# A change to a kernel

A Trainium2 kernel in Tile for eight cores. Each change is traced through the code before it is run; then its result is given, and at the end why.

## The inputs

From the reference program:

~~~python
D_MODEL = 1024
BATCH = 1
SEQ = 512
DEPTH = 2
GRID_W = 64
CTX_LEN = 256
N_MIXERS = 2
N_A_LAYERS = (DEPTH + N_MIXERS - 1) // N_MIXERS
N_B_LAYERS = DEPTH // N_MIXERS
DN_ALPHA = (2.0 * DEPTH) ** 0.25
DN_BETA = (8.0 * DEPTH) ** -0.25
LN_EPS = 1e-5
CHUNK = 128
ROWS_PER_CHUNK = CHUNK // GRID_W
A_WIDTH = D_MODEL
A_HEADS = 8
A_GROUP = A_WIDTH // A_HEADS
GLA_HEADS = 4
GLA_DK = D_MODEL // 2 // GLA_HEADS
GLA_DV = D_MODEL // GLA_HEADS
GLA_QK = GLA_HEADS * GLA_DK
GLA_V = GLA_HEADS * GLA_DV
GLA_GATE_RANK = 16
GLA_TAU = 16.0
GLA_CHUNK = 64
GLA_IN = 2 * GLA_QK + 2 * GLA_V + 2 * GLA_GATE_RANK
PEER_HEADS = 8
PEER_NKEYS = 128
PEER_EXPERTS = PEER_NKEYS * PEER_NKEYS
PEER_QDIM = 128
PEER_HALF = PEER_QDIM // 2
PEER_TOPK = 16
PEER_BLOCK = 128
kernel_name = "hybrid_chunkmlp_gla_peer_prefix_dit"
_drawn_inputs = setup_float32
def setup_float32(seed: int = 0) -> dict:
    key = jax.random.key(0)
    ks = jax.random.split(key, 24)
    f32 = jnp.float32
    def nrm(k, shape, s):
        return jax.random.normal(k, shape, f32) * s
    d = D_MODEL
    return {
        "x": nrm(ks[0], (BATCH, SEQ, d), 1.0),
        "c": nrm(ks[1], (BATCH, d), 1.0),
        "ctx": nrm(ks[2], (BATCH, CTX_LEN, d), 1.0),
        "c_ctx": nrm(ks[3], (d,), 1.0),
        "w_mod": nrm(ks[4], (DEPTH, d, 6 * d), 0.5 * d ** -0.5),
        "b_mod": nrm(ks[5], (DEPTH, 6 * d), 0.01),
        "ln_g": 1.0 + nrm(ks[6], (DEPTH, 2, d), 0.01),
        "ln_b": nrm(ks[7], (DEPTH, 2, d), 0.01),
        "a_w_in": nrm(ks[8], (N_A_LAYERS, d, 2 * A_WIDTH), d ** -0.5),
        "a_norm_g": 1.0 + nrm(ks[9], (N_A_LAYERS, A_WIDTH), 0.01),
        "a_norm_b": nrm(ks[10], (N_A_LAYERS, A_WIDTH), 0.01),
        "a_w_s": nrm(ks[11], (N_A_LAYERS, A_HEADS, CHUNK, CHUNK), CHUNK ** -0.5),
        "a_b_s": 1.0 + nrm(ks[12], (N_A_LAYERS, A_HEADS, CHUNK), 0.01),
        "a_w_out": nrm(ks[13], (N_A_LAYERS, A_WIDTH, d), DN_BETA * A_WIDTH ** -0.5),
        "b_w_in": nrm(ks[14], (N_B_LAYERS, d, GLA_IN), d ** -0.5),
        "b_w_gate": nrm(ks[15], (N_B_LAYERS, 2, GLA_GATE_RANK, GLA_QK), GLA_GATE_RANK ** -0.5),
        "b_gate_bias": nrm(ks[16], (N_B_LAYERS, 2, GLA_QK), 0.01),
        "b_gn_g": 1.0 + nrm(ks[17], (N_B_LAYERS, GLA_V), 0.01),
        "b_w_out": nrm(ks[18], (N_B_LAYERS, GLA_V, d), DN_BETA * GLA_V ** -0.5),
        "p_w_q": nrm(ks[19], (DEPTH, d, PEER_HEADS * PEER_QDIM), d ** -0.5),
        "p_keys": nrm(ks[20], (DEPTH, 2, PEER_NKEYS, PEER_HALF), PEER_HALF ** -0.5),
        "p_u": nrm(ks[21], (DEPTH, PEER_EXPERTS, d), d ** -0.5),
        "p_v": nrm(ks[22], (DEPTH, PEER_EXPERTS, d), DN_BETA),
    }
def setup_float32(seed=0):
    import zlib
    import numpy as np
    out = dict(_drawn_inputs(seed))
    spreads = {}
    factors = {'ctx': 6.189,
     'c_ctx': 8.0,
     'b_mod': 4.544,
     'a_norm_g': 37.309,
     'a_norm_b': 40.541,
     'a_b_s': 42.475,
     'b_w_gate': 3.952,
     'b_gate_bias': 8.0,
     'b_gn_g': 64.0}
    for name, (base, spread) in spreads.items():
        noise = np.random.default_rng([zlib.crc32(name.encode()), seed]).standard_normal(out[name].shape)
        drawn = base * np.exp(spread * noise) if base else spread * noise
        out[name] = __import__('jax').numpy.asarray(drawn.astype(out[name].dtype))
    for name, factor in factors.items():
        out[name] = (out[name] * factor).astype(out[name].dtype)
    return out
def setup_inputs():
    return {k: jnp.asarray(v).astype(jnp.bfloat16) for k, v in setup_float32(0).items()}
~~~

## The kernel

This version passes the check below. Parts that the changes do not touch are left out, as marked.

~~~python
import math
from concourse import mybir, bass
AF = mybir.ActivationFunctionType
OP = mybir.AluOpType
BF = mybir.dt.bfloat16
F32 = mybir.dt.float32
I32 = mybir.dt.int32
U16 = mybir.dt.uint16
GROUPS = [list(range(8))]
ALPHA = 4.0 ** 0.25
EPS = 1e-5
ALL8 = ("core_a", "core_b", "hbm")
# ... lines 13 to 25 left out
class K:
    def __init__(self, tc, ins, outs):
        self.tc, self.nc, self.ins, self.out = tc, tc.nc, ins, outs[0]
# ... lines 29 to 33 left out
    def xreduce(self, out, in_, pattern, stream=None):
        with self.tc.collective(replica_groups=GROUPS, shared_outs=[out], shared_ins=[in_], sems=1, stream=stream) as cc:
            (recv,) = cc.sems
            inc = cc.remote_dma_broadcast_einops(out, in_, remote_sem=recv, reduce=pattern, op=OP.add)
            cc.wait_inc(recv, inc, acquire=[out], acquire_for_writing=[in_])
    def big(self, dt=F32, n=1024):
        return self.psb.tile([128, n], dt, name="big", tag="big")
    def sm(self, dt=F32):
        return self.pss.tile([128, 512 if dt == F32 else 1024], dt, name="sm", tag="sm")
    def after(self, dst, src):
        self.nc.gpsimd.tensor_copy(dst, src)
    def consts(self, tp):
        nc, cp = self.nc, self.cp
# ... lines 47 to 54 left out
        self.idf = cp.tile([128, 128], F32, name="idf")
        nc.vector.tensor_scalar(self.idf[:], iof[:], pf[:], None, OP.is_equal)
        self.idb = cp.tile([128, 128], BF, name="idb")
# ... lines 58 to 62 left out
        same = tp.tile([128, 128], F32, name="same")
        nc.vector.tensor_scalar(same[:], iof[:], 64.0, jc[:], OP.is_ge, OP.is_equal)
        self.gmask = cp.tile([128, 2, 128], F32, name="gmask")
# ... lines 66 to 83 left out
        self.sel = cp.tile([4, 2], F32, name="sel")
        nc.vector.tensor_copy(self.sel[:, 1:2], par[:])
# ... lines 86 to 96 stand in the diff
        nc.vector.tensor_copy(self.sc4[:, :, 0:2], sc[:])
# ... lines 98 to 115 stand in the diff
        wm = self.modp.tile([128, 8, 768], BF, name="wm", tag="wm", bufs=1)
        for k in range(0, 8, 4):
            self.nc.sync.dma_start(out=wm[:, k:k + 4, :], in_=self.ins["w_mod"][l, k * 128:(k + 4) * 128, :].rearrange("(k p) c -> p k c", p=128))
        return wm
    def mod_layer(self, l, wm):
        nc = self.nc
        ps = self.sm()
        for i in range(6):
            for k in range(8):
                nc.tensor.matmul(ps[:, 4 * i:4 * i + 4], lhsT=wm[:, k, i * 128:(i + 1) * 128], rhs=self.sc4[:, k, :], start=k == 0, stop=k == 7)
        pm = self.modp.tile([128, 6, 4], F32, name=f"pm{l}")
# ... lines 127 to 148 stand in the diff
        B = self.cp.tile([128, 8, 2], F32, name=name + "B")
        g = self.lng(l, j).unsqueeze(2).to_broadcast([128, 8, 2])
        b = self.lnb(l, j).unsqueeze(2).to_broadcast([128, 8, 2])
        nc.vector.scalar_tensor_tensor(G[:], s, 1.0, g, OP.add, OP.mult)
        nc.vector.scalar_tensor_tensor(B[:], s, 1.0, b, OP.add, OP.mult)
        nc.vector.tensor_add(B[:], B[:], sh)
        return G, B
# ... lines 156 to 172 stand in the diff
        nc.scalar.dma_start(out=kn[:], in_=self.ins["p_keys"][l].rearrange("h k d -> k h d"))
        ps = self.sm(BF)
        nc.tensor.transpose(ps[:, 0:128], kn[:].rearrange("p a b -> p (a b)"), self.idb[:])
        if l == 1:
            kb = self.cp.tile([128, 128], BF, name="kb1")
            nc.vector.tensor_copy(kb[:], ps[:, 0:128])
            return kb
        kb = self.cp.tile([128, 256], BF, name=f"kb{l}")
        nc.vector.memset(kb[:], 0.0)
        nc.vector.tensor_copy(kb[0:64, 0:128], ps[0:64, 0:128])
        nc.vector.tensor_copy(kb[64:128, 128:256], ps[64:128, 0:128])
        return kb
# ... lines 185 to 200 left out
    def ln_core(self, y, n, r0, r1, sfx=""):
        nc = self.nc
        T = r1 - r0
# ... lines 204 to 230 left out
    def to_hT(self, n, r0, r1, G, B, ps, hi, lo, h32):
        nc = self.nc
        T = r1 - r0
# ... lines 234 to 252 left out
    def chunk_mlp(self, pool):
        nc, ins = self.nc, self.ins
        xn = pool.tile([128, 6, 1024], BF, name="xn")
        nc.sync.dma_start(out=xn[:, 0:4], in_=ins["x"][0].rearrange("(t p) d -> p t d", p=128))
        nc.sync.dma_start(out=xn[:, 4:6], in_=ins["ctx"][0].rearrange("(t p) d -> p t d", p=128))
# ... lines 258 to 265 stand in the diff
            for k in range(8):
# ... lines 267 to 272 stand in the diff
        nc.tensor.transpose(psw[:, 0:128], ws[:], self.idb[:])
# ... lines 274 to 277 left out
        psr = self.sm()
# ... lines 279 to 285 left out
        s1 = pool.tile([128, 8, 2], F32, name="s1p")
# ... lines 287 to 289 left out
        nc.vector.tensor_sub(shs[:, :, 2:4], sh, shs[:, :, 0:2])
# ... lines 291 to 303 stand in the diff
        bu = pool.tile([128, 4], F32, name="bu")
# ... lines 305 to 307 left out
        psv = self.sm()
# ... lines 309 to 327 left out
        for g, (a, b) in enumerate(((0, 512), (512, 768))):
            ps = self.sm()
            for k in range(8):
                nc.tensor.matmul(ps[:, 0:b - a], lhsT=whi[g][:, k, 0:128], rhs=xT[:, k, a:b], start=k == 0, stop=False)
                nc.tensor.matmul(ps[:, 0:b - a], lhsT=wlo[g][:, k, 0:128], rhs=xT[:, k, a:b], start=False, stop=k == 7)
            nc.scalar.activation(ug[:, a:b], ps[:, 0:b - a], AF.Gelu_apprx_tanh, bias=bus[:, g:g + 1])
# ... lines 334 to 352 stand in the diff
                o = ps[:, (t - a) * 128:(t - a + 1) * 128]
# ... lines 354 to 361 left out
        for o, w, a in ((0, 64, 0), (64, 32, 512)):
            sv = us[:, a:a + 8 * w].rearrange("p (s t) -> p s t", t=w)
            nc.scalar.copy(uss[:, :, 0, o:o + w], sv)
# ... lines 365 to 390 stand in the diff
            self.after(V[0:1, q * 4, 0:1], gate)
            self.nc.sync.dma_start(out=V[:, q * 4:(q + 1) * 4, :], in_=self.ins["p_v"][l, q * 512:(q + 1) * 512, :].rearrange("(e p) d -> p e d", p=128))
        return V
    def peer(self, l, n, lr, T, pool, wp):
        nc, ins = self.nc, self.ins
        hl = pool.tile([128, 2, 8, T], BF, name="hhl", tag="P", bufs=2)
        h32 = pool.tile([128, 8, T], F32, name="h32", tag="P", bufs=2)
        hi, lo = hl[:, 0], hl[:, 1]
        self.to_hT(n, 0, T, *self.GB2[l], self.big() if T > 64 else self.sm(), hi, lo, h32[:])
# ... lines 400 to 405 stand in the diff
            o = psq[:, (h // 4) * 512 + (h % 4) * T:(h // 4) * 512 + (h % 4) * T + T]
# ... lines 407 to 410 left out
        qhl = pool.tile([128, 2, 2, 4 * T], BF, name="qhl", tag="Wr", bufs=2)
        qhi, qlo = qhl[:, 0], qhl[:, 1]
# ... lines 413 to 418 stand in the diff
            for hp in range(4):
                ps = self.sm()
# ... lines 421 to 437 left out
        else:
            Q, H = 128, 4
            sE = wp.tile([128, 8, 128], F32, name="sE", tag="Ws", bufs=2)
            for hp in range(2):
                ps = self.sm()
                for i in range(4):
                    h = hp * 4 + i
                    sl = slice((h % 4) * T, (h % 4) * T + T)
                    for f in range(2):
                        pr = slice(f * 64, f * 64 + 64)
# ... lines 448 to 459 left out
            for f in range(2):
                for hh in range(2):
                    eng = nc.scalar.copy if f else nc.vector.tensor_copy
                    eng(v1[hh * 64:hh * 64 + 64, :, f, :], vs[f * 64:f * 64 + 64, hh * 4:hh * 4 + 4, :])
        idi = wp.tile([Q, H, 2, 16], I32, name="idi")
        nc.vector.tensor_scalar(idi[:], v1[:].bitcast(I32), 127, None, OP.bitwise_and)
# ... lines 466 to 471 stand in the diff
            off = 0
# ... lines 473 to 519 left out
        nc.vector.tensor_scalar(un[:, 2], p16i, 0x7FFF, None, OP.bitwise_and)
# ... lines 521 to 526 stand in the diff
                nc.tensor.transpose(pst[:, i * 128:i * 128 + T], ub[:, i, :], self.idb[0:T, 0:T])
            else:
                for hh in range(2):
                    pr = slice(hh * 64, hh * 64 + 64)
# ... lines 531 to 533 left out
        NG = T // 16
        order = [4, 5, 0, 1, 2, 3][6 - NG:] if NG == 6 else list(range(NG))
        wr4 = self.tabp.tile([128, 4, 8, 256], BF, name="wq", tag="wq", bufs=1)
        Wr = {g: wr4[:, g] for g in range(4)}
        for g in order:
            if g >= 4:
                w = pool.tile([128, 8, 256], BF, name="Wr", tag="Wr", bufs=2)
                Wr[g] = w[:]
            Ws = wp.tile([128, 8, 16, 16], BF, name="Ws", tag="Ws", bufs=2)
            for t8 in range(2):
# ... lines 544 to 550 left out
                for t4 in range(2):
                    ps = self.sm()
                    for tt in range(4):
                        nc.tensor.matmul(ps[:, tt * 128:(tt + 1) * 128], lhsT=B[:, :, t4 * 4 + tt], rhs=A[:, :, t4 * 4 + tt], start=True, stop=True)
# ... lines 555 to 588 stand in the diff
                nc.vector.tensor_mul(pt[:, cs], ps[:, cs], self.g2[l][g // 4][:, cs])
            self.xreduce(red[g * 16:(g + 1) * 16, :], pt[:], "R (S j) f -> S j f", stream="red")
    def load_gla(self, gp):
        nc, ins = self.nc, self.ins
# ... lines 593 to 605 left out
        self.gnh = gp.tile([128, 1], F32, name="gnh")
        nc.gpsimd.tensor_scalar(self.gnh[:], self.vc[:, 66:67], 0.5, None, OP.mult)
    def gla_front(self, n, r0, r1, he, hi, stream):
        self.to_hT(n, r0, r1, *self.GB1, self.sm(), hi, None, None)
        self.xchg(he, hi.rearrange("p k t -> p (k t)"), stream=stream, repeat="R p f -> S p R f")
# ... lines 611 to 624 stand in the diff
            for t in range(2):
                nc.tensor.matmul(ps[:, t * 256:(t + 1) * 256], lhsT=glT[0:49, (t2 * 2 + t) * 128:(t2 * 2 + t + 1) * 128],
                                 rhs=self.wgate[:], start=True, stop=True)
            nc.scalar.activation(sp[:, t2 * 2:t2 * 2 + 2].rearrange("p t d c -> p (t d c)"), ps[:], AF.Softplus, scale=-1.0)
        return sp
    def decays(self, NT, sp, gp, nm):
        nc = self.nc
        n = NT // 64
        ps = self.sm()
        for d in range(2):
            for t in range(NT // 128):
                nc.tensor.matmul(ps[:, d * n + 2 * t:d * n + 2 * t + 2], lhsT=sp[:, t, d, :], rhs=self.csel[:], start=True, stop=True)
        dec = gp.tile([128, 2, n], F32, name="dec" + nm)
        nc.scalar.activation(dec[:].rearrange("p d n -> p (d n)"), ps[:, 0:2 * n], AF.Exp, scale=-1.0 / 16)
        return dec
    def tokmajor(self, src, n, dst):
        nc = self.nc
        ps = self.sm(BF)
        for t in range(n):
            nc.tensor.transpose(ps[:, t * 128:(t + 1) * 128], src[:, t * 128:(t + 1) * 128], self.idb[:])
        nc.vector.tensor_copy(dst.rearrange("p n c -> p (n c)"), ps[:, 0:n * 128])
# ... lines 646 to 652 stand in the diff
        nc.vector.tensor_copy(kf[:], ps[:, 0:256])
        ps = self.sm()
# ... lines 655 to 660 stand in the diff
        for d in range(2):
            for t in range(2):
                nc.tensor.matmul(ps[:, (d * 2 + t) * 128:(d * 2 + t + 1) * 128], lhsT=sp[:, t, d, :], rhs=self.gmex[:, d, :], start=True, stop=True)
        E = gp.tile([128, 2, 256], F32, name="Ec")
        nc.scalar.activation(E[:].rearrange("p d t -> p (d t)"), ps[:], AF.Exp, scale=-1.0 / 16)
        dec = self.decays(256, sp, gp, "c")
        ken = gp.tile([128, 2, 256], BF, name="kenc")
# ... lines 668 to 673 stand in the diff
                c = i if d == 0 else 3 - i
                pr = slice((c % 2) * 64, (c % 2) * 64 + 64)
                ps = self.sm()
                nc.tensor.matmul(ps[:, 0:128], lhsT=ket[pr, d * 2 + c // 2, :], rhs=vt[pr, c // 2, :], start=True, stop=True)
                if i == 0:
                    nc.vector.tensor_copy(self.S[d][:], ps[:, 0:128])
                else:
                    nc.vector.scalar_tensor_tensor(self.S[d][:], self.S[d][:], dec[:, d, c:c + 1], ps[:, 0:128], OP.mult, OP.add)
# ... lines 682 to 765 stand in the diff
        nc.scalar.activation(sq[:], oc[:], AF.Square)
        psv = self.sm()
# ... lines 768 to 773 stand in the diff
        nc.vector.tensor_tensor(yr[:], oc[:], ve[:].rearrange("p (h t) -> p h t", t=64).unsqueeze(2).to_broadcast([128, 4, 2, 64]), OP.mult)
        ps = self.big()
        for j in range(2):
# ... lines 777 to 782 stand in the diff
            nc.vector.tensor_mul(y[0:64, cs], ps[0:64, cs], self.g1[1][:, cs])
            nc.vector.scalar_tensor_tensor(y[0:64, cs], xres[0:64, cs], ALPHA, y[0:64, cs], OP.mult, OP.add)
        return y
    def run(self):
        tc, nc, ins = self.tc, self.nc, self.ins
        self.pid = nc.sync.partition_id()
        self.head = nc.sync.snap(self.pid // 2)
        self.g1, self.g2 = [None, None], [None, None]
        def stage(name, side=None):
            return tc.alloc_tile_pool(name=name, bufs=1, side=side, reuse_waits="tile")
        def wq_load(l, gate):
            self.wq = self.tabp.tile([128, 8, 1024], BF, name="wq", tag="wq", bufs=1)
            self.after(self.wq[0:1, 0, 0:1], gate)
# ... lines 796 to 818 stand in the diff
            G, Wr, red, V = self.peer(0, n, lr, 96, pool, wp)
            wp.release()
# ... lines 821 to 846 stand in the diff
            pool.release()
            gp.release()
# ... lines 849 to 855 stand in the diff
            fo = pool.tile([64, 1024], BF, name="fo")
            nc.vector.tensor_mul(n[0:64, :], n[0:64, :], lr[0:64, 0, :])
            nc.vector.tensor_add(fo[:], n[0:64, :], lr[0:64, 1, :])
            fr = pool.tile([64, 8, 1024], BF, name="G", tag="G")
# ... lines 860 to 865 left out
~~~

## The check

Each version is built for the chip and then run in the instruction-level simulator with its race detector on. The run must end, and the outputs must be finite and agree with the reference within bounds. A version can fail by a data race, a semaphore race, a deadlock, NaN or inf, wrong values, a read of memory that it has not written, or a refusal by the build. The simulator fills memory that was never written with NaN and refuses most reads of bytes that still belong to an earlier tile. Tile gives a tile its slot at its first write; tiles of one tag take their slots in the order in which the code first writes them, while other ready work may be reordered; a deadlock over slots is found when the kernel is built.

## Change 1, to the kernel above

~~~diff
--- before.py
+++ after.py
@@ -86,11 +86,14 @@
         nc.vector.tensor_scalar(self.sel[:, 0:1], self.sel[:, 1:2], -1.0, 1.0, OP.mult, OP.add)
     def vectors(self):
         nc, cp, ins = self.nc, self.cp, self.ins
-        rows = cp.tile([16, 128], BF, name="crows")
+        rows = cp.tile([28, 128], BF, name="crows")
         nc.scalar.dma_start(out=rows[0:8, :], in_=ins["c"][:, :].rearrange("o (k p) -> (o k) p", p=128))
         nc.scalar.dma_start(out=rows[8:16, :], in_=ins["c_ctx"][:].rearrange("(k p) -> k p", p=128))
+        nc.scalar.dma_start(out=rows[16:28, :], in_=ins["b_mod"][:, :].rearrange("l (i p) -> (l i) p", p=128))
         ps = self.sm(BF)
-        nc.tensor.transpose(ps[:, 0:16], rows[:], self.idb[0:16, 0:16])
+        nc.tensor.transpose(ps[:, 0:28], rows[:], self.idb[0:28, 0:28])
+        self.bm = cp.tile([128, 12], F32, name="bm")
+        nc.vector.tensor_copy(self.bm[:], ps[:, 16:28])
         sc = cp.tile([128, 8, 2], F32, name="sc")
         nc.scalar.activation(sc[:].rearrange("p k g -> p g k"), ps[:, 0:16].rearrange("p (g k) -> p g k", g=2), AF.Silu)
         self.sc4 = cp.tile([128, 8, 4], BF, name="sc4")
@@ -98,18 +101,16 @@
         nc.vector.tensor_sub(self.sc4[:, :, 2:4], sc[:], self.sc4[:, :, 0:2])
     def vectors2(self):
         nc, cp, ins = self.nc, self.cp, self.ins
-        rows = cp.tile([80, 128], BF, name="vrows")
-        nc.gpsimd.dma_start(out=rows[68:80, :], in_=ins["b_mod"][:, :].rearrange("l (i p) -> (l i) p", p=128))
+        rows = cp.tile([67, 128], BF, name="vrows")
         nc.gpsimd.dma_start(out=rows[64:65, :], in_=ins["a_norm_g"][:, :])
         nc.gpsimd.dma_start(out=rows[65:66, :], in_=ins["a_norm_b"][:, :])
         nc.gpsimd.dma_start(out=rows[66:67, :], in_=ins["b_gn_g"][:, :])
-        nc.gpsimd.dma_start(out=rows[67:68, :], in_=ins["b_gn_g"][:, :])
         nc.gpsimd.dma_start(out=rows[0:32, :], in_=ins["ln_g"][:, :, :].rearrange("l j (k p) -> (l j k) p", p=128))
         nc.gpsimd.dma_start(out=rows[32:64, :], in_=ins["ln_b"][:, :, :].rearrange("l j (k p) -> (l j k) p", p=128))
         ps = self.sm(BF)
-        nc.tensor.transpose(ps[:, 0:80], rows[:], self.idb[0:80, 0:80])
-        self.vc = cp.tile([128, 80], F32, name="vc")
-        nc.vector.tensor_copy(self.vc[:], ps[:, 0:80])
+        nc.tensor.transpose(ps[:, 0:67], rows[:], self.idb[0:67, 0:67])
+        self.vc = cp.tile([128, 67], F32, name="vc")
+        nc.vector.tensor_copy(self.vc[:], ps[:, 0:67])
         self.lng = lambda l, j: self.vc[:, (l * 2 + j) * 8:(l * 2 + j) * 8 + 8]
         self.lnb = lambda l, j: self.vc[:, 32 + (l * 2 + j) * 8:32 + (l * 2 + j) * 8 + 8]
     def mod_load(self, l):
@@ -127,22 +128,23 @@
         nc.vector.tensor_copy(pm[:], ps[:, 0:24].rearrange("p (i g) -> p i g", g=4))
         mo = self.modp.tile([128, 6, 2], F32, name=f"mo{l}")
         nc.vector.tensor_add(mo[:], pm[:, :, 0:2], pm[:, :, 2:4])
-        nc.vector.tensor_add(mo[:], mo[:], self.vc[:, 68 + 6 * l:74 + 6 * l].unsqueeze(2).to_broadcast([128, 6, 2]))
+        nc.vector.tensor_add(mo[:], mo[:], self.bm[:, 6 * l:6 * l + 6].unsqueeze(2).to_broadcast([128, 6, 2]))
         mr = self.cp.tile([128, 6, 8, 2], F32, name=f"mr{l}")
         self.xchg(mr[:].rearrange("p a k g -> p (a k g)").rearrange("p (r f) -> p r f", r=8), mo[:].rearrange("p i g -> p (i g)"), repeat="R p f -> S p R f")
         return mr
     def mod_row(self, col, spans, t):
         nc = self.nc
-        cb = self.modp.tile([128, 8, 128], F32, name="cb", tag="cb", bufs=1)
+        cb = self.rowp.tile([128, 8, 128], F32, name="cb", tag="cb", bufs=2)
         for g, a, b in spans:
             nc.vector.tensor_copy(cb[:, :, a:b], col[:, :, g:g + 1].to_broadcast([128, 8, b - a]))
         T = spans[-1][2]
-        for j in range(2):
-            ps = self.sm()
-            for k in range(4):
-                nc.tensor.matmul(ps[0:T, k * 128:(k + 1) * 128], lhsT=cb[:, j * 4 + k, 0:T], rhs=self.idf[:], start=True, stop=True)
-            nc.scalar.copy(t[:, j * 512:(j + 1) * 512], ps[0:T, :])
-        return t
+        def go():
+            for j in range(2):
+                ps = self.sm()
+                for k in range(4):
+                    nc.tensor.matmul(ps[0:T, k * 128:(k + 1) * 128], lhsT=cb[:, j * 4 + k, 0:T], rhs=self.idf[:], start=True, stop=True)
+                nc.scalar.copy(t[:, j * 512:(j + 1) * 512], ps[0:T, :])
+        return t, go
     def gb(self, l, j, sh, s, name):
         nc = self.nc
         G = self.cp.tile([128, 8, 2], F32, name=name + "G")
@@ -156,17 +158,23 @@
     def load_ut(self, l):
         nc = self.nc
         UT = self.tabp.tile([128, 16, 8, 128], BF, name="UT", tag="UT", bufs=1)
-        for e2 in range(8):
-            us = self.tabp.tile([128, 2, 1024], BF, name="ust", tag="ust", bufs=2)
-            nc.sync.dma_start(out=us[:], in_=self.ins["p_u"][l, e2 * 256:(e2 + 1) * 256, :].rearrange("(a p) d -> p a d", p=128))
-            for a in range(2):
-                et = e2 * 2 + a
-                ps = self.pst.tile([128, 1024], BF, name="tp", tag="tp")
-                for k in range(8):
-                    nc.tensor.transpose(ps[:, k * 128:(k + 1) * 128], us[:, a, k * 128:(k + 1) * 128], self.idb[:])
-                eng = nc.scalar.copy if a else nc.vector.tensor_copy
-                eng(UT[:, et].rearrange("p k e -> p (k e)"), ps[:])
+        box = []
+        def unit(et):
+            if et % 2 == 0:
+                us = self.tabp.tile([128, 2, 1024], BF, name="ust", tag="ust", bufs=2)
+                nc.sync.dma_start(out=us[:], in_=self.ins["p_u"][l, et * 128:(et + 2) * 128, :].rearrange("(a p) d -> p a d", p=128))
+                box.append(us)
+            ps = self.pst.tile([128, 1024], BF, name="tp", tag="tp")
+            for k in range(8):
+                nc.tensor.transpose(ps[:, k * 128:(k + 1) * 128], box[-1][:, et % 2, k * 128:(k + 1) * 128], self.idb[:])
+            eng = nc.scalar.copy if et % 2 else nc.vector.tensor_copy
+            eng(UT[:, et].rearrange("p k e -> p (k e)"), ps[:])
+        self.units = [lambda et=et: unit(et) for et in range(16)]
         return UT
+    def fill(self, n=16):
+        for u in self.units[:n]:
+            u()
+        self.units = self.units[n:]
     def load_keys(self, l):
         nc = self.nc
         kn = self.cp.tile([128, 2, 64], BF, name=f"kn{l}")
@@ -258,8 +266,9 @@
         wi = pool.tile([128, 8, 256], BF, name="wi")
         for o, c in ((128, 1024), (0, 0)):
             nc.sync.dma_start(out=wi[:, :, o:o + 128], in_=ins["a_w_in"][0, :, bass.ds(self.pid * 128 + c, 128)].rearrange("(k p) c -> p k c", p=128))
-        self.vectors2()
         mr = self.mr0 = self.mod_layer(0, self.wm0)
+        wm1 = self.mod_load(1)
+        self.UT = self.load_ut(0)
         xT = self.cp.tile([128, 8, 768], BF, name="he", tag="he", bufs=1)
         for t in range(6):
             ps = self.sm(BF)
@@ -267,6 +276,7 @@
                 nc.tensor.transpose(ps[:, k * 128:(k + 1) * 128], xn[:, t, k * 128:(k + 1) * 128], self.idb[:])
             eng = nc.scalar.copy if t % 2 else nc.vector.tensor_copy
             eng(xT[:, :, t * 128:(t + 1) * 128], ps[:].rearrange("p (k t) -> p k t", t=128))
+        self.vectors2()
         ws = pool.tile([128, 128], BF, name="ws")
         nc.gpsimd.dma_start(out=ws[:], in_=ins["a_w_s"][0, 0, :, :])
         psw = self.sm(BF)
@@ -291,13 +301,18 @@
         wsp = self.tabp.tile([128, 4, 8, 256], BF, name="wq", tag="wq", bufs=1)
         whi = [wsp[:, 0], wsp[:, 1]]
         wlo = [wsp[:, 2], wsp[:, 3]]
-        for c0 in (128, 0):
-            cs = slice(c0, c0 + 128)
-            for g in range(2):
-                w32 = pool.tile([128, 8, 128], F32, name="w32", tag="w32", bufs=2)
-                nc.vector.tensor_mul(w32[:], wi[:, :, cs], s1[:, :, g:g + 1].to_broadcast([128, 8, 128]))
-                nc.scalar.copy(whi[g][:, :, cs], w32[:])
-                (nc.vector if c0 else nc.gpsimd).tensor_sub(wlo[g][:, :, cs], w32[:], whi[g][:, :, cs])
+        def scaled(c0, g):
+            w32 = pool.tile([128, 8, 128], F32, name="w32", tag="w32", bufs=2)
+            nc.vector.tensor_mul(w32[:], wi[:, :, c0:c0 + 128], s1[:, :, g:g + 1].to_broadcast([128, 8, 128]))
+            nc.scalar.copy(whi[g][:, :, c0:c0 + 128], w32[:])
+            return w32
+        def rest(c0, g, w32, eng):
+            eng.tensor_sub(wlo[g][:, :, c0:c0 + 128], w32[:], whi[g][:, :, c0:c0 + 128])
+        wv = [scaled(128, g) for g in range(2)]
+        for g in range(2):
+            rest(128, g, wv[g], nc.vector)
+        for g in range(2):
+            rest(0, g, scaled(0, g), nc.gpsimd)
         psc = self.sm()
         for k in range(8):
             nc.tensor.matmul(psc[:, 0:4], lhsT=wi[:, k, 0:128], rhs=shs[:, k, :], start=k == 0, stop=k == 7)
@@ -334,19 +349,21 @@
         wo = self.tabp.tile([128, 8, 1024], BF, name="V", tag="V", bufs=1)
         self.after(wo[0:1, 0, 0:1], mr[0:1, 0, 0, 0:1])
         nc.sync.dma_start(out=wo[:], in_=ins["a_w_out"][0].rearrange("(k p) d -> p k d", p=128))
+        mr1 = self.mod_layer(1, wm1)
         mv = pool.tile([128, 6, 2], F32, name="mv6")
         for t in range(6):
             nc.vector.bn_aggr(mv[:, t, :], str_[:, :, t * 6:(t + 1) * 6])
         rs = pool.tile([128, 6], F32, name="rs6")
         self.rstd(rs[:], mv[:, :, 1], pool, "r6")
-        vn = pool.tile([128, 6, 128], F32, name="vn")
+        vn = pool.tile([128, 6, 128], F32, name="vn", tag="w32", bufs=2)
         for t in range(6):
             nc.vector.tensor_scalar(vn[:, t, :], vg[:, t, :], mv[:, t, 0:1], rs[:, t:t + 1], OP.subtract, OP.mult)
+        self.fill(5)
         vhi = pool.tile([128, 6, 128], BF, name="vhi")
         vlo = pool.tile([128, 6, 128], BF, name="vlo")
         nc.scalar.copy(vhi[:], vn[:])
         nc.vector.tensor_sub(vlo[:], vn[:], vhi[:])
-        us = pool.tile([128, 768], F32, name="us")
+        us = pool.tile([128, 768], F32, name="us", tag="w32", bufs=2)
         for a, b in ((0, 4), (4, 6)):
             ps = self.sm()
             for t in range(a, b):
@@ -365,26 +382,37 @@
             nc.vector.tensor_sub(uss[:, :, 1, o:o + w], sv, uss[:, :, 0, o:o + w])
         usr = pool.tile([128, 8, 192], BF, name="usr")
         self.xchg(usr[:], uss[:].rearrange("p s h t -> p s (h t)"), rearrange="R p S f -> S p R f")
-        self.g1[0] = self.mod_row(mr[:, 2], ((0, 0, 64), (1, 64, 96)), self.modp.tile([96, 1024], F32, name="g1_0"))
+        self.g1[0], go = self.mod_row(mr[:, 2], ((0, 0, 64), (1, 64, 96)), self.modp.tile([96, 1024], F32, name="g1_0"))
+        go()
         self.GB2 = [self.gb(0, 0, mr[:, 3], mr[:, 4], "m02"), None]
+        self.fill(2)
         ps = self.big()
         for r in range(8):
             for h in range(2):
                 for j in range(2):
                     nc.tensor.matmul(ps[0:96, j * 512:(j + 1) * 512], lhsT=usr[:, r, h * 96:(h + 1) * 96],
                                      rhs=wo[:, r, j * 512:(j + 1) * 512], start=r == 0 and h == 0, stop=r == 7 and h == 1)
+        self.kb = [self.load_keys(0), self.load_keys(1)]
+        rows = [self.mod_row(mr[:, 5], ((g, 0, 128),), self.cp.tile([128, 1024], BF, name=f"g2_0{g}")) for g in range(2)]
+        self.g2[0] = [r[0] for r in rows]
+        self.go0 = [r[1] for r in rows]
+        self.go0[0]()
+        self.fill(2)
         y = self.lnp.tile([96, 1024], F32, name="y")
         nc.vector.tensor_mul(y[:], ps[0:96, :], self.g1[0][:])
         nc.vector.scalar_tensor_tensor(y[:], xo[:], ALPHA, y[:], OP.mult, OP.add)
+        self.mods1(mr1)
         return y
-    def mods0_rest(self):
-        self.g2[0] = [self.mod_row(self.mr0[:, 5], ((g, 0, 128),), self.cp.tile([128, 1024], BF, name=f"g2_0{g}")) for g in range(2)]
-    def mods1(self):
-        mr = self.mod_layer(1, self.mod_load(1))
+    def mods1(self, mr):
+        self.mr1 = mr
         self.GB1 = self.gb(0, 1, mr[:, 0], mr[:, 1], "m11")
-        self.g1[1] = self.mod_row(mr[:, 2], ((0, 0, 64),), self.cp.tile([64, 1024], BF, name="g1_1"))
-        self.g2[1] = [self.mod_row(mr[:, 5], ((0, 0, 128),), self.cp.tile([128, 1024], BF, name="g2_1"))]
         self.GB2[1] = self.gb(1, 0, mr[:, 3], mr[:, 4], "m12")
+    def rows1(self):
+        mr = self.mr1
+        self.g1[1], go1 = self.mod_row(mr[:, 2], ((0, 0, 64),), self.cp.tile([64, 1024], BF, name="g1_1"))
+        t, go2 = self.mod_row(mr[:, 5], ((0, 0, 128),), self.cp.tile([128, 1024], BF, name="g2_1"))
+        self.g2[1] = [t]
+        return go1, go2
     def load_v(self, l, gate):
         V = self.tabp.tile([128, 16, 1024], BF, name="V", tag="V", bufs=1)
         for q in range(4):
@@ -400,6 +428,9 @@
         he = self.cp.tile([128, 8, 8 * T], BF, name="he", tag="he", bufs=1)
         self.xchg(he[:], hi.rearrange("p k t -> p (k t)"), repeat="R p f -> S p R f")
         V = self.load_v(l, he[0:1, 0, 0:1])
+        if l == 0:
+            self.go0[1]()
+            self.fill(3)
         self.resid(n, lr, T)
         psq = self.big()
         for h in range(8):
@@ -413,6 +444,26 @@
         qv = psq[:].rearrange("p (b f) -> p b f", b=2)[:, :, 0:4 * T]
         nc.scalar.copy(qhi, qv)
         nc.vector.tensor_sub(qlo, qv, qhi)
+        UT = self.UT
+        G = pool.tile([128, 16, 8, T], BF, name="G")
+        left = list(range(16))
+        def mm1(n):
+            for et in left[:n]:
+                self.fill(1)
+                ps = self.big()
+                for k in range(8):
+                    w = UT[:, et, k, :]
+                    if T == 96:
+                        for hf in range(2):
+                            nc.tensor.matmul(ps[:, hf * 512:hf * 512 + 384], lhsT=w, rhs=he[:, 4 * hf:4 * hf + 4, k * T:(k + 1) * T],
+                                             start=k == 0, stop=k == 7)
+                    else:
+                        nc.tensor.matmul(ps[:, 0:512], lhsT=w, rhs=he[:, :, k * T:(k + 1) * T], start=k == 0, stop=k == 7)
+                if T == 96:
+                    nc.scalar.activation(G[:, et].rearrange("p (b r) t -> p b (r t)", b=2), ps[:].rearrange("p (b f) -> p b f", b=2)[:, :, 0:384], AF.Gelu_apprx_tanh)
+                else:
+                    nc.scalar.activation(G[:, et].rearrange("p r t -> p (r t)"), ps[:, 0:512], AF.Gelu_apprx_tanh)
+            del left[:n]
         if l == 0:
             Q, H = T, 8
             sEs = [wp.tile([T, 4, 2, 128], F32, name=f"sE{i}", tag="Ws", bufs=2) for i in range(2)]
@@ -466,6 +517,7 @@
         idx = idi[:].bitcast(F32)
         nc.vector.tensor_scalar(idx[:, :, 0], idi[:, :, 0], float(2 ** 22), float(2 ** 29), OP.mult, OP.add)
         nc.vector.tensor_scalar(idx[:, :, 1], idi[:, :, 1], float(2 ** 15), None, OP.mult)
+        mm1(5 if l == 0 else 4)
         cs = wp.tile([Q, H, 50], F32, name="cs")
         ck = wp.tile([Q, H, 50], F32, name="ck")
         for dst, src, eng in ((cs, v1, nc.vector), (ck, idx, nc.gpsimd)):
@@ -521,6 +573,7 @@
         ub = wp.tile([Q, 3, H * 16], BF, name="ub")
         nc.vector.tensor_copy(ub[:, 0:2], un[:, 0:2])
         nc.vector.tensor_copy(ub[:, 2].bitcast(U16), un[:, 2])
+        mm1(3)
         pst = self.sm(BF)
         for i in range(3):
             if l == 0:
@@ -555,34 +608,30 @@
                     q = t8 * 8 + t4 * 4
                     nc.scalar.copy(Ws[:].rearrange("p s i t -> p (s i) t")[:, :, q:q + 4], ps[:].rearrange("p (t i) -> p i t", t=4))
             self.xchg(Wr[g], Ws[:].rearrange("p s i t -> p s (i t)"), rearrange="R p S f -> S p R f")
-        UT = self.load_ut(l)
-        G = pool.tile([128, 16, 8, T], BF, name="G")
-        for et in range(16):
-            ps = self.big()
-            for k in range(8):
-                w = UT[:, et, k, :]
-                if T == 96:
-                    for hf in range(2):
-                        nc.tensor.matmul(ps[:, hf * 512:hf * 512 + 384], lhsT=w, rhs=he[:, 4 * hf:4 * hf + 4, k * T:(k + 1) * T],
-                                         start=k == 0, stop=k == 7)
-                else:
-                    nc.tensor.matmul(ps[:, 0:512], lhsT=w, rhs=he[:, :, k * T:(k + 1) * T], start=k == 0, stop=k == 7)
-            if T == 96:
-                nc.scalar.activation(G[:, et].rearrange("p (b r) t -> p b (r t)", b=2), ps[:].rearrange("p (b f) -> p b f", b=2)[:, :, 0:384], AF.Gelu_apprx_tanh)
-            else:
-                nc.scalar.activation(G[:, et].rearrange("p r t -> p (r t)"), ps[:, 0:512], AF.Gelu_apprx_tanh)
+            mm1(1)
+        self.Pq = {}
+        mm1(len(left) - 1)
+        self.start_P(order[0], G, Wr, pool, 0, 8)
+        mm1(1)
         red = self.lnp.tile([96, 1024], BF, name="red")
+        self.start_P(order[0], G, Wr, pool, 8, 16)
         return G, Wr, red, V
-    def values(self, l, gs, G, Wr, red, V, pool):
-        nc = self.nc
-        for g in gs:
-            P = pool.tile([128, 16, 8, 16], BF, name="P", tag="P", bufs=2)
-            nc.vector.tensor_mul(P[:], G[:, :, :, g * 16:(g + 1) * 16], Wr[g].rearrange("p r (i t) -> p i r t", t=16))
+    def start_P(self, g, G, Wr, pool, e0, e1):
+        if g not in self.Pq:
+            self.Pq[g] = pool.tile([128, 16, 8, 16], BF, name="P", tag="P", bufs=2)
+        self.nc.vector.tensor_mul(self.Pq[g][:, e0:e1], G[:, e0:e1, :, g * 16:(g + 1) * 16], Wr[g][:, :, e0 * 16:e1 * 16].rearrange("p r (i t) -> p i r t", t=16))
+    def values(self, l, gs, G, Wr, red, V, pool, nxt):
+        nc = self.nc
+        for q, g in enumerate(gs):
+            P = self.Pq[g]
             ps = self.big()
             for e in range(16):
                 for j in range(2):
                     nc.tensor.matmul(ps[:, j * 512:(j + 1) * 512], lhsT=P[:, e].rearrange("p r t -> p (r t)"),
                                      rhs=V[:, e, j * 512:(j + 1) * 512], start=e == 0, stop=e == 15)
+            n = gs[q + 1] if q + 1 < len(gs) else nxt
+            if n is not None:
+                self.start_P(n, G, Wr, pool, 0, 16)
             pt = pool.tile([128, 1024], BF, name="pt", tag="pt", bufs=2)
             for j in range(2):
                 cs = slice(j * 512, j * 512 + 512)
@@ -611,14 +660,17 @@
     def proj(self, o, M, c0, rhs):
         for k in range(8):
             self.nc.tensor.matmul(o, lhsT=self.wg[:, k, c0:c0 + M], rhs=rhs(k), start=k == 0, stop=k == 7)
-    def gates(self, NT, rhs, gp, nm):
+    def gl_proj(self, NT, rhs, gp, nm):
         nc = self.nc
         glT = gp.tile([64, NT], BF, name="glT" + nm)
         nc.gpsimd.memset(glT[:], 1.0)
         ps = self.sm()
         self.proj(ps[0:64, 0:NT], 64, 512, rhs)
         for d in range(2):
-            nc.vector.tensor_copy(glT[32 * d:32 * d + 16, :], ps[32 * d:32 * d + 16, 0:NT])
+            (nc.scalar.copy if d else nc.vector.tensor_copy)(glT[32 * d:32 * d + 16, :], ps[32 * d:32 * d + 16, 0:NT])
+        return glT
+    def gates(self, NT, glT, gp, nm):
+        nc = self.nc
         sp = gp.tile([128, NT // 128, 2, 128], F32, name="sp" + nm)
         for t2 in range(NT // 256):
             ps = self.sm()
@@ -646,7 +698,8 @@
     def gla_ctx(self, he, gp):
         nc = self.nc
         rhs = lambda k: he[:, :, k * 32:(k + 1) * 32]
-        sp = self.gates(256, rhs, gp, "c")
+        glT = self.gl_proj(256, rhs, gp, "c")
+        sp = self.gates(256, glT, gp, "c")
         ps = self.sm()
         self.proj(ps[:, 0:256], 128, 128, rhs)
         kf = gp.tile([128, 256], F32, name="kfc")
@@ -655,6 +708,7 @@
         self.proj(ps[:, 0:256], 128, 256, rhs)
         vT = gp.tile([128, 256], BF, name="vTc")
         nc.scalar.copy(vT[:], ps[:, 0:256])
+        yield
         vt = gp.tile([128, 2, 128], BF, name="vtc")
         self.tokmajor(vT[:], 2, vt[:])
         ps = self.sm()
@@ -668,6 +722,7 @@
         nc.vector.tensor_mul(ken[:], E[:], kf[:].unsqueeze(1).to_broadcast([128, 2, 256]))
         ket = gp.tile([128, 4, 128], BF, name="ketc")
         self.tokmajor(ken[:].rearrange("p d t -> p (d t)"), 4, ket[:])
+        yield
         self.S = [gp.tile([128, 128], F32, name=f"S{d}") for d in range(2)]
         for i in range(4):
             for d in range(2):
@@ -682,84 +737,103 @@
     def gla(self, he, xres, wo, pool):
         nc, ins = self.nc, self.ins
         rhs = lambda k: he[:, :, k * 64:(k + 1) * 64]
-        sp = self.gates(512, rhs, pool, "l")
+        glT = self.gl_proj(512, rhs, pool, "l")
         kf = pool.tile([128, 512], F32, name="kf")
-        ps = self.sm()
-        self.proj(ps[:], 128, 128, rhs)
-        nc.vector.tensor_copy(kf[:], ps[:])
+        psk = self.sm()
+        self.proj(psk[:], 128, 128, rhs)
+        nc.vector.tensor_copy(kf[:], psk[:])
+        sp = self.gates(512, glT, pool, "l")
+        psv = self.sm()
+        self.proj(psv[:], 128, 256, rhs)
+        vT = pool.tile([128, 512], BF, name="vT")
+        nc.vector.tensor_copy(vT[:], psv[:])
         pb = self.big()
-        for d in range(2):
-            for t in range(4):
-                nc.tensor.matmul(pb[:, d * 512 + t * 128:d * 512 + (t + 1) * 128], lhsT=sp[:, t, d, :], rhs=self.gmask[:, d, :], start=True, stop=True)
-        dec = self.decays(512, sp, pool, "l")
         kin = pool.tile([128, 2, 512], BF, name="kin")
         ken = pool.tile([128, 2, 512], BF, name="ken")
         qin = pool.tile([128, 2, 512], BF, name="qin")
         ket = pool.tile([128, 2, 4, 128], BF, name="ket")
         for d in range(2):
-            E2 = pool.tile([128, 512], F32, name="E", tag="E", bufs=4)
-            nc.scalar.activation(E2[:], pb[:, d * 512:(d + 1) * 512], AF.Exp, scale=1.0 / 16)
-            nc.vector.tensor_mul(kin[:, d], kf[:], E2[:])
+            for t in range(4):
+                nc.tensor.matmul(pb[:, d * 512 + t * 128:d * 512 + (t + 1) * 128], lhsT=sp[:, t, d, :], rhs=self.gmask[:, d, :], start=True, stop=True)
+        vt = pool.tile([128, 4, 128], BF, name="vt")
+        dec = self.decays(512, sp, pool, "l")
+        self.tokmajor(vT[:], 4, vt[:])
+        psq = self.sm()
+        self.proj(psq[:], 128, 0, rhs)
+        E2 = []
+        for d in range(2):
+            E2.append(pool.tile([128, 512], F32, name="E", tag="E", bufs=4))
+            nc.scalar.activation(E2[d][:], pb[:, d * 512:(d + 1) * 512], AF.Exp, scale=1.0 / 16)
+        qf = pool.tile([128, 512], F32, name="qf")
+        nc.scalar.mul(qf[:], psq[:], 128.0 ** -0.5)
+        for d in range(2):
+            nc.vector.tensor_mul(kin[:, d], kf[:], E2[d][:])
             nc.vector.tensor_tensor(ken[:, d].rearrange("p (n c) -> p n c", c=64), kin[:, d].rearrange("p (n c) -> p n c", c=64),
                                     dec[:, d].unsqueeze(2).to_broadcast([128, 8, 64]), OP.mult)
+        E1 = []
+        for d in range(2):
+            E1.append(pool.tile([128, 512], F32, name="E", tag="E", bufs=4))
+            nc.scalar.activation(E1[d][:], pb[:, d * 512:(d + 1) * 512], AF.Exp, scale=-1.0 / 16)
+            nc.gpsimd.tensor_mul(qin[:, d], qf[:], E1[d][:])
+        psr = self.big()
+        self.proj(psr[:, 0:512], 128, 384, rhs)
+        for d in range(2):
             self.tokmajor(ken[:, d], 4, ket[:, d])
-        vT = pool.tile([128, 512], BF, name="vT")
-        ps = self.sm()
-        self.proj(ps[:], 128, 256, rhs)
-        nc.scalar.copy(vT[:], ps[:])
-        vt = pool.tile([128, 4, 128], BF, name="vt")
-        self.tokmajor(vT[:], 4, vt[:])
-        qf = pool.tile([128, 512], F32, name="qf")
-        ps = self.sm()
-        self.proj(ps[:], 128, 0, rhs)
-        nc.scalar.mul(qf[:], ps[:], 128.0 ** -0.5)
-        for d in range(2):
-            E1 = pool.tile([128, 512], F32, name="E", tag="E", bufs=4)
-            nc.scalar.activation(E1[:], pb[:, d * 512:(d + 1) * 512], AF.Exp, scale=-1.0 / 16)
-            nc.gpsimd.tensor_mul(qin[:, d], qf[:], E1[:])
+        snd = pool.tile([128, 8, 2, 64], BF, name="snd")
+        th = pool.tile([128, 512], F32, name="th")
         Sb = pool.tile([128, 2, 8, 128], BF, name="Sb")
+        KV = {}
+        def kv(i, d):
+            c = i if d == 0 else 7 - i
+            if d == 0:
+                KV[i] = self.sm()
+            pr = slice((c % 2) * 64, (c % 2) * 64 + 64)
+            nc.tensor.matmul(KV[i][:, d * 128:(d + 1) * 128], lhsT=ket[pr, d, c // 2, :], rhs=vt[pr, c // 2, :], start=True, stop=True)
+        at = [None] * 4
+        def att(m):
+            ts = slice(m * 128, (m + 1) * 128)
+            ps = self.pst.tile([128, 512], F32, name="tp", tag="tp")
+            for d in range(2):
+                nc.tensor.matmul(ps[:, d * 128:(d + 1) * 128], lhsT=kin[:, d, ts], rhs=qin[:, d, ts], start=True, stop=True)
+            at[m] = pool.tile([128, 2, 128], BF, name="at", tag="at", bufs=4)
+            nc.vector.tensor_tensor(at[m][:], ps[:, 0:256].rearrange("p (d c) -> p d c", d=2), self.gmask[:], OP.mult)
+        nc.scalar.activation(th[:], psr[:, 0:512], AF.Tanh, scale=0.5)
         for i in range(8):
+            if i < 7:
+                for d in range(2):
+                    kv(i, d)
             for d in range(2):
                 c = i if d == 0 else 7 - i
                 S = self.S[d]
                 nc.scalar.copy(Sb[:, d, c], S[:])
-                if i == 7:
-                    continue
-                ps = self.sm()
-                pr = slice((c % 2) * 64, (c % 2) * 64 + 64)
-                nc.tensor.matmul(ps[:, 0:128], lhsT=ket[pr, d, c // 2, :], rhs=vt[pr, c // 2, :], start=True, stop=True)
-                nc.vector.scalar_tensor_tensor(S[:], S[:], dec[:, d, c:c + 1], ps[:, 0:128], OP.mult, OP.add)
+                if i < 7:
+                    nc.vector.scalar_tensor_tensor(S[:], S[:], dec[:, d, c:c + 1], KV[i][:, d * 128:(d + 1) * 128], OP.mult, OP.add)
+            if i % 2 == 0:
+                att(i // 2)
+        nc.vector.scalar_tensor_tensor(th[:], th[:], 1.0, psr[:, 0:512], OP.add, OP.mult)
+        nc.scalar.activation(snd[:, :, 1, :], th[:].rearrange("p (s t) -> p s t", t=64), AF.Copy, scale=self.gnh[:])
         pso = self.big()
         for m in range(4):
             ts = slice(m * 128, (m + 1) * 128)
-            ps = self.sm()
             for d in range(2):
-                nc.tensor.matmul(ps[:, d * 128:(d + 1) * 128], lhsT=kin[:, d, ts], rhs=qin[:, d, ts], start=True, stop=True)
-            at = pool.tile([128, 2, 128], BF, name="at", tag="at", bufs=2)
-            nc.vector.tensor_tensor(at[:], ps[:, 0:256].rearrange("p (d c) -> p d c", d=2), self.gmask[:], OP.mult)
-            nc.tensor.matmul(pso[:, ts], lhsT=vt[:, m, :], rhs=at[:, 0], start=True, stop=False)
-            nc.tensor.matmul(pso[:, ts], lhsT=vt[:, m, :], rhs=at[:, 1], start=False, stop=False)
+                nc.tensor.matmul(pso[:, ts], lhsT=vt[:, m, :], rhs=at[m][:, d], start=d == 0, stop=False)
             for d in range(2):
                 for cc in range(2):
                     c = 2 * m + cc
                     cs = slice(c * 64, (c + 1) * 64)
                     nc.tensor.matmul(pso[:, cs], lhsT=Sb[:, d, c], rhs=qin[:, d, cs], start=False, stop=d == 1 and cc == 1)
-        snd = pool.tile([128, 8, 2, 64], BF, name="snd")
-        psr = self.sm()
-        self.proj(psr[:], 128, 384, rhs)
-        th = pool.tile([128, 512], F32, name="E", tag="E", bufs=4)
-        nc.scalar.activation(th[:], psr[:], AF.Tanh, scale=0.5)
-        nc.vector.scalar_tensor_tensor(th[:], th[:], 1.0, psr[:], OP.add, OP.mult)
-        nc.scalar.activation(snd[:, :, 1, :], th[:].rearrange("p (s t) -> p s t", t=64), AF.Copy, scale=self.gnh[:])
         nc.vector.tensor_copy(snd[:, :, 0, :], pso[:, 0:512].rearrange("p (s t) -> p s t", t=64))
         rc = pool.tile([128, 8, 2, 64], BF, name="rc")
         self.xchg(rc[:].rearrange("p r a t -> p r (a t)"), snd[:].rearrange("p s a t -> p s (a t)"), rearrange="R p S f -> S p R f")
+        go1, go2 = self.rows1()
+        go1()
+        self.fill(4)
         ov = rc[:, :, 0, :].rearrange("p (h f) t -> p h f t", f=2)
         rvw = rc[:, :, 1, :].rearrange("p (h f) t -> p h f t", f=2)
         psm = self.sm()
         for f in range(2):
             nc.tensor.matmul(psm[:, 0:256], lhsT=self.inv256[:], rhs=ov[:, :, f, :], start=f == 0, stop=f == 1)
-        oc = pool.tile([128, 4, 2, 64], F32, name="E", tag="E", bufs=4)
+        oc = pool.tile([128, 4, 2, 64], F32, name="oc")
         mub = psm[:, 0:256].rearrange("p (h t) -> p h t", t=64).unsqueeze(2).to_broadcast([128, 4, 2, 64])
         nc.vector.tensor_tensor(oc[:], ov, mub, OP.subtract)
         sq = pool.tile([128, 4, 2, 64], BF, name="sq")
@@ -768,6 +842,8 @@
         for f in range(2):
             nc.tensor.matmul(psv[:, 0:256], lhsT=self.inv256[:], rhs=sq[:, :, f, :], start=f == 0, stop=f == 1)
         nc.gpsimd.tensor_mul(oc[:], oc[:], rvw)
+        go2()
+        self.fill(3)
         ve = pool.tile([128, 256], F32, name="veg")
         self.rstd(ve[:], psv[:, 0:256], pool, "vg")
         yr = pool.tile([128, 4, 2, 64], BF, name="yr")
@@ -777,6 +853,7 @@
             for r in range(8):
                 nc.tensor.matmul(ps[0:64, j * 512:(j + 1) * 512], lhsT=yr[:, r // 2, r % 2, :], rhs=wo[:, r, j * 512:(j + 1) * 512],
                                  start=r == 0, stop=r == 7)
+        self.fill(6)
         y = self.lnp.tile([96, 1024], F32, name="y")
         for j in range(2):
             cs = slice(j * 512, j * 512 + 512)
@@ -796,23 +873,23 @@
             nc.sync.dma_start(out=self.wq[:], in_=ins["p_w_q"][l].rearrange("(k p) d -> p k d", p=128))
         def add_res(y, xres, red, r0, r1):
             nc.vector.scalar_tensor_tensor(y[r0:r1, :], xres[r0:r1, :], ALPHA, red[r0:r1, :], OP.mult, OP.add)
-        with tc.sbuf_pool(name="cp", bufs=1) as self.cp, tc.sbuf_pool(name="lnp", bufs=1) as self.lnp, \
+        ET = mybir.EngineType
+        with tc.manual_schedule(engines={ET.PE, ET.Activation, ET.DVE}), \
+                tc.sbuf_pool(name="cp", bufs=1) as self.cp, tc.sbuf_pool(name="lnp", bufs=1) as self.lnp, \
                 tc.sbuf_pool(name="tabp", bufs=1) as self.tabp, \
                 tc.psum_pool(name="psb", bufs=2) as self.psb, tc.psum_pool(name="pss", bufs=3) as self.pss, tc.psum_pool(name="pst", bufs=1) as self.pst:
             newy = lambda: self.lnp.tile([96, 1024], F32, name="y")
             newn = lambda: self.lnp.tile([96, 1024], F32, name="n")
-            self.modp, pool = stage("modp"), stage("mlp")
+            self.modp, pool = stage("modp", "right"), stage("mlp")
+            self.rowp = self.modp
             self.wm0 = self.mod_load(0)
             self.consts(pool)
             self.vectors()
             y = self.chunk_mlp(pool)
-            self.kb = [self.load_keys(0), self.load_keys(1)]
             wq_load(0, self.mr0[0:1, 0, 0, 0:1])
             n = newn()
             self.ln_core(y, n, 0, 96)
             lr = self.load_lr(0, 0, 96)
-            self.mods0_rest()
-            self.mods1()
             pool.release()
             self.modp.release()
             wp, pool = stage("wp0", "right"), stage("peer0")
@@ -821,26 +898,33 @@
             gp = stage("gp", "right")
             self.load_gla(gp)
             lr = self.load_lr(0, 1, 64)
-            self.values(0, [4, 5], G, Wr, red, V, pool)
-            self.values(0, [0, 1, 2, 3], G, Wr, red, V, pool)
+            self.UT = self.load_ut(1)
+            self.values(0, [4, 5, 0], G, Wr, red, V, pool, 1)
+            y = newy()
+            add_res(y, n, red, 64, 96)
+            self.ln_core(y, n, 64, 96, "c")
+            self.values(0, [1], G, Wr, red, V, pool, 2)
             he = self.cp.tile([128, 8, 768], BF, name="he", tag="he", bufs=1)
             hel, hec = he[:, :, 256:768], he[:, :, 0:256]
-            y = newy()
+            self.gla_front(n, 64, 96, hec, gp.tile([128, 8, 32], BF, name="hic")[:], "ctx")
+            self.values(0, [2], G, Wr, red, V, pool, 3)
+            more = self.gla_ctx(hec, gp)
+            next(more)
+            self.values(0, [3], G, Wr, red, V, pool, None)
+            next(more)
             add_res(y, n, red, 0, 64)
-            add_res(y, n, red, 64, 96)
-            self.ln_core(y, n, 64, 96, "c")
-            self.gla_front(n, 64, 96, hec, gp.tile([128, 8, 32], BF, name="hic")[:], "ctx")
             self.ln_core(y, n, 0, 64)
+            self.fill(1)
             self.gla_front(n, 0, 64, hel, gp.tile([128, 8, 64], BF, name="hil")[:], None)
-            self.gla_ctx(hec, gp)
+            next(more, None)
             xres = self.resid(n, lr, 64)
             pool.release()
-            pool = stage("gla")
+            self.rowp = pool = stage("gla")
             wo = self.tabp.tile([128, 8, 1024], BF, name="V", tag="V", bufs=1)
             self.after(wo[0:1, 0, 0:1], hel[0:1, 0, 0:1])
             nc.sync.dma_start(out=wo[:], in_=ins["b_w_out"][0].rearrange("(k p) d -> p k d", p=128))
+            wq_load(1, hel[0:1, 0, 0:1])
             y = self.gla(hel, xres, wo, pool)
-            wq_load(1, hel[0:1, 0, 0:1])
             n = newn()
             self.ln_core(y, n, 0, 64)
             lr = self.load_lr(1, 0, 64)
@@ -849,7 +933,7 @@
             wp, pool = stage("wp1", "right"), stage("peer1")
             G, Wr, red, V = self.peer(1, n, lr, 64, pool, wp)
             lr = self.load_lr(1, 1, 64)
-            self.values(1, [0, 1, 2, 3], G, Wr, red, V, pool)
+            self.values(1, [0, 1, 2, 3], G, Wr, red, V, pool, None)
             y = newy()
             add_res(y, n, red, 0, 64)
             self.ln_core(y, n, 0, 64)
~~~

### Trace

1. Hunks in order.
- `vectors`: `crows` grows to 28 rows; `b_mod` goes to rows 16:28 and into `self.bm`.
- `vectors2`: `vrows` and `vc` shrink to 67.
- `mod_layer`: reads `bm`.
- `mod_row`: `cb` comes from `self.rowp`, bufs=2; its matmuls move into a closure `go`.
- `load_ut`: sixteen units, run by `fill`.
- `chunk_mlp`: `wm1`, UT, `vectors2`, the w32 split, `vn`/`us` under tag `w32`, and rows for `g2`.
- `peer`: `mm1` is spread out, `start_P` is added, and `go0[1]` is called inside.
- `values`: the next P is started early.
- `gates` is split; `gla_ctx` is a generator.
- `gla`: new order, `KV[i]` shared by both directions, `att` in pool `pst`, `oc` in its own tag.
- `run`: `manual_schedule` for PE, Activation and DVE; new order of stages.

2. `crows`: DMAs fill 0:8, 8:16 and 16:28, which is all 28 rows. The transpose writes `ps[:, 0:28]` and `bm` takes 16:28, with layer l at 6l:6l+6. `vrows`: 0:32, 32:64, 64, 65 and 66 are written, which is 67 rows. The odd bf16 transpose zeroes the half-word at column 67, by the Trainium skill's PSUM page; `ps[:, 0:67]` does not read it. `gnh` reads 66:67, which is `b_gn_g`. The first printed readers of `vc` (`gb`, `gnh`) come after the moved `vectors2`. The users in lines 274 to 289 are left out, but they also follow it.

3. Units. Layer 0 fills 5+2+2+3 = 12 before `mm1`. Each `mm1` trip then calls `fill(1)`: trip 0 builds unit 12 and reads `UT[:, 0]`; trip 3 builds unit 15; trip 15 builds nothing. Layer 1 fills 1+4+3+6 = 14, and trips 0 and 1 build 14 and 15. An even unit appends its `us` and the odd one reads `box[-1]`, so the pair agrees. `load_ut(1)` replaces an empty list. The UT slot is rewritten first at `self.fill(1)`, after every `mm1` of layer 0.

4. `mm1` counts. Layer 0: 5+3+6 = 14, then `len(left) - 1` = 1, `start_P(…, 0, 8)`, then 1 more and `start_P(…, 8, 16)`. Layer 1: 4+3+4 = 11, then 4, then 1. G[0:8] and G[8:16] exist before each read. `order[0]` is 4 or 0, equal to the first group of `values`. The Wr slice `e0 * 16:e1 * 16` holds 16 tokens for each i, which matches G.

5. Slots of P under in-order engines: `hhl`, `h32`, P4, P5, P0 and so on over two slots. P0 takes P4's slot, and it is traced after P4's matmuls (`e` 0..15) on PE. DVE waits for PE work that does not need P0, so no cycle forms. In `psb` the order, after the tile that layer 0 gives to `to_hT`, is `psq`, then the `mm1` tiles, these last each read by one activation before the slot returns. That closes too.

6. `cb`: does a closure read it too late? Row g1_0 takes slot 0 and `go()` runs at once. The g2_00 row takes slot 1 and g2_01 takes slot 0. `self.go0[0]()` runs in `chunk_mlp`, but `self.go0[1]()` runs in `peer`, after `self.modp.release()` and `stage("wp0", "right")`. The `cb` of g2_01 is thus read after its pool is released. The first printed writes to `wp` tiles (`sE…`) come after `psq`, later than `go0[1]` in PE order, so the bytes probably remain. Whether the builder accepts a traced read after release is unknown, and nothing printed decides it. This stays open as a possible refusal.

7. `w32`: the two tiles of `wv` are both live and bufs=2. `rest(128, g, …)` frees them before `scaled(0, 0)`. `vn` and `us` (3072 bytes each) fit the 4096-byte slots. In DVE order `wv`'s readers precede the third write, so there is no cycle.

8. `gla`, order of `sm` tiles over three banks: gl, psk, gates 0, gates 1, psv, decays, tokmajor, psq, tokmajor twice, then KV. Each is read out before its slot recurs: `vT` is copied before psq takes psv's slot. `pb` and `psr` hold both `big` slots; `pso` needs `pb`, whose last read is the second `E1` exponential, traced earlier. No deadlock is seen. E takes four tiles with bufs=4.

9. KV. The old code had, inside the loop over d, `ps = self.sm()` and then one matmul, so each direction had its own bank. Now `if d == 0: KV[i] = self.sm()`, and both calls write `KV[i][:, d * 128:(d + 1) * 128]`, which lies in one 2 KiB bank and all four quadrants. The contraction rows are `pr = slice((c % 2) * 64, (c % 2) * 64 + 64)`.
- i=0: d=0 gives c=0, partitions 0:64; d=1 gives c=7, partitions 64:128.
- i=3: c=3 gives 64:128; c=4 gives 0:64.
- i=6: c=6 gives 0:64; c=1 gives 64:128.
Since c and 7-c differ in parity, all seven trips pair different row tiles of the array.

10. What orders the pair? The two matmuls are adjacent on PE, with the same operand tensors already produced and no reader between them. The DVE read of `KV[i]` comes after both, so it puts no wait between them. Does PE queue order suffice? The Trainium skill's PSUM page says different row tiles may not access one bank at the same time, that software must synchronise them, and that two such writes into one bank × quadrant raise a collision at 4 or more fp32 columns; here there are 128. Its TensorE page says matmuls on distinct row groups run concurrently, starting about 4 ns apart. Disjoint columns do not help. Tile gives two TensorE instructions in one bank queue order only, which is not enough across row tiles. The suspicion is confirmed.

11. Remaining places. `att` runs K=128 for both directions in one bank: one row tile, safe. In `pso`, `start` is true once per m, and m finishes before the next start clears the bank's bits. The loop over i in `gla_ctx` keeps a separate `sm` for each d. `th` and `oc` have their own tiles. `qin` on gpsimd reads only SBUF. `wq_load(1)` follows the last Wr read. `next(more)` twice plus `next(more, None)` ends the generator, so `S` is final before `gla`.

12. The pair in `KV[i]` is unordered on every schedule, with manual or automatic order, and recurs seven times. The late `cb` read depends on unseen behaviour of pool release and ranks second, although it would show earlier if refused. The forecast is a PSUM bank conflict between row tiles, reported as a race.

Verdict before the run: it fails with a data race (chance of passing: 14 in 100).

### Result

The version failed with a data race.

~~~text
concourse.bass_interp.WorkerRaceCondition: Worker process crashed during simulation: 1 (exit code 1), 2 (exit code 1), 3 (exit code 1), 4 (exit code 1), 5 (exit code 1), 6 (exit code 1), 7 (exit code 1), 8 (exit code 1)
Worker 1 raised bass_rust.PsumBankConflict: PSUM bank conflict (core 0): PE WRITE(sm_2517) and the earlier PE WRITE(sm_2517) both use PSUM bank 6, partitions 0-31, and nothing orders them: the earlier instruction is PE instruction #2602 and engine PE is only synchronized with PE instructions through #2600. PSUM collision: two Tensor Engine matmuls from different row tiles (stationary operands at SBUF partitions 0 and 64, tiling mode 64x128) write the same PSUM bank quadrant (partitions 0-127 and 0-127) without ordering. The PE array runs different row tiles of one tiling mode concurrently; on  [cut]
Prior Instruction I-2518 :  PE Matmult wait:S[Activation_88]>=112 out=[dt.float32@sm_2517_set:[[512, 128], [1, 128]]] in=[dt.bfloat16@vt_2449_set:[[512, 64], [1, 128]], dt.bfloat16@ket_2440_set:[[1024, 64], [1, 128]]] start_tensor_calc=True stop_tensor_calc=True tile_size=(64, 128) tile_position=(0, 0) ldweights=False  layer=timed_kernel
Current Instruction I-2519 :  PE Matmult out=[dt.float32@sm_2517_set+128:[[512, 128], [1, 128]]] in=[dt.bfloat16@vt_2449_set+33152:[[512, 64], [1, 128]], dt.bfloat16@ket_2440_set+66432:[[1024, 64], [1, 128]]] start_tensor_calc=True stop_tensor_calc=True tile_size=(64, 128) tile_position=(64, 0) ldweights=False  update:S[PE_88]+=2 layer=timed_kernel
Prior Instruction Traceback:
File "kernel.py", line 949, in kernel
K(tc, ins, outs).run()
File "kernel.py", line 927, in run
y = self.gla(hel, xres, wo, pool)
File "kernel.py", line 804, in gla
kv(i, d)
~~~

## Trying a fix

Steps 9 and 10 found this fault: I-2518 and I-2519 are the `kv(i, d)` pair, at positions (0, 0) and (64, 0), both writing `sm_2517` in bank 6. The message is cut after that. The repair gives each direction its own `sm` tile; no other printed pair shares a bank so.

~~~diff
--- before.py
+++ after.py
@@ -786,8 +786,7 @@
         def kv(i, d):
             c = i if d == 0 else 7 - i
-            if d == 0:
-                KV[i] = self.sm()
+            KV[i, d] = self.sm()
             pr = slice((c % 2) * 64, (c % 2) * 64 + 64)
-            nc.tensor.matmul(KV[i][:, d * 128:(d + 1) * 128], lhsT=ket[pr, d, c // 2, :], rhs=vt[pr, c // 2, :], start=True, stop=True)
+            nc.tensor.matmul(KV[i, d][:, 0:128], lhsT=ket[pr, d, c // 2, :], rhs=vt[pr, c // 2, :], start=True, stop=True)
         at = [None] * 4
         def att(m):
@@ -808,5 +807,5 @@
                 nc.scalar.copy(Sb[:, d, c], S[:])
                 if i < 7:
-                    nc.vector.scalar_tensor_tensor(S[:], S[:], dec[:, d, c:c + 1], KV[i][:, d * 128:(d + 1) * 128], OP.mult, OP.add)
+                    nc.vector.scalar_tensor_tensor(S[:], S[:], dec[:, d, c:c + 1], KV[i, d][:, 0:128], OP.mult, OP.add)
             if i % 2 == 0:
                 att(i // 2)
~~~

Two live tiles of tag `sm` occupy two banks, so the row tiles never meet in one. Seven trips now take fourteen tiles over three slots; each reused slot waits for a DVE read traced earlier, so no cycle forms, and PSUM stays at eight banks. The risk is a later fault that the crash hid: the tail of `gla`, the rows of `rows1`, or `peer` of layer 1 with its spread-out `mm1`. Chance of passing: 80 in 100.

The patched version passed the check.

The patched version passed (it was not run on a chip). The patch cures the fault and adds only the slot waits of the extra tiles; it gives up the shared tile per trip, not the early issue of both matmuls. The forecast says "each reused slot waits for a DVE read"; the first tile of the loop takes the slot of `psq`, which `nc.scalar.mul(qf[:], psq[:], 128.0 ** -0.5)` reads on the Scalar engine.

## Why change 1 failed

The deciding rule is in the message and on the Trainium skill's PSUM page: different row tiles of one tiling mode must not write one bank × quadrant unsynchronised. Before the change, `ps = self.sm()` inside the loop over d gave each matmul its own bank, and slot reuse waited for the old tile's reader. A chip would be harmed: that page gives error 1004 as measured for such writes at 4 or more fp32 columns.

The trace in hindsight. The forecast before the run was right. Steps 9 and 10 decided it, and both hold: they found the pair by the parity of c and 7-c and saw that queue order was too little.

Step 2 leaned partly on left-out lines for readers of `vc`. Step 6 guessed that "the bytes probably remain" and left a build refusal open. The patched version keeps the late `cb` read and passed, so builder and simulator accept it. The candidate that step 12 ranked second was therefore no fault that the check finds.

To carry over. When a change merges matmul outputs into one PSUM tile, compute the start partition of each stationary operand and the quadrants of each output: if matmuls from different row tiles of one tiling mode (here partitions 0:64 and 64:128) write one bank × quadrant, they need separate banks or quadrants, or a wait or an explicit drain between them, even at disjoint columns.
